# Transformer trunk with two mixers and two product-key expert layers

A Trainium2 kernel in Tile, and a series of changes to it. Each change is traced through the code, then its result is given.

A 256-token trunk runs an even mixer (attention and retention heads), a gated odd mixer and two `peer` layers, each phase ending in a `Norm` or `Final`. `Stream` loads weights through eight `raw` slots; weights that are not used whole are split into an fp32r part by ScalarE and a bf16 remainder by VectorE or GpSimd, a few sources ahead of the matmuls. `peer` uses the rows of `HG` from 48 on as scratch (`scr`) for top-16 selection, whose pieces a credit-based `Pump` emits between matmul trips, while the dense loop writes `HG` row by row. 160 tokens take the dense path over all experts and 96 take `Gather`, which fetches rows by the indices in `IG` and weighs them by the gate weights there. The framework derives the waits from tile accesses in code order, so a read is ordered after the writes emitted before it.

## The inputs

The reference program's inputs, by name, type and shape:

~~~text
x: float32 [1, 256, 1024]
norm_mix: float32 [2, 1024]
norm_ffn: float32 [2, 1024]
even_w_in: float32 [1, 1024, 3584]
even_w_out: float32 [1, 1024, 1024]
odd_w_in: float32 [1, 1024, 3072]
odd_conv: float32 [1, 3, 1024]
odd_w_out: float32 [1, 1024, 1024]
peer_w_q: float32 [2, 1024, 2048]
peer_sub_keys: float32 [2, 8, 2, 128, 128]
peer_u: float32 [2, 16384, 1024]
peer_v: float32 [2, 16384, 1024]
final_norm: float32 [1024]
~~~

## The kernel

This version passes the check below. Parts that the changes do not touch are left out, as marked.

~~~python
from contextlib import ExitStack
import numpy as np
import concourse.bass as bass
import concourse.tile as tile
from concourse import mybir
from concourse._compat import with_exitstack
F32 = mybir.dt.float32
F32R = mybir.dt.float32r
BF16 = mybir.dt.bfloat16
U32 = mybir.dt.uint32
AF = mybir.ActivationFunctionType
OP = mybir.AluOpType
AX = mybir.AxisListType
PSUM = bass.MemoryType.PSUM
P = 128
S = 256
D = 1024
ND = D // P
EPS = 1e-6
HD = 128
SCALE = HD ** -0.5
NH = 4
PH = 8
NK = 128
TK = 16
NPAIR = 2 * PH
NEG = -3.0e38
WIDTHS = [TK // (a + 1) for a in range(TK)]
STARTS = [sum(WIDTHS[:a]) for a in range(TK)]
NC = sum(WIDTHS)
TG = 96
TD = S - TG
STEPS = TG
SUB = 32
RAW = 8
ROWS = 2
MORE = 4
GT = 4
SCR = 48
NG = TD // GT
C_ID = 0
C_IO = C_ID + P
C_ST = C_IO + P
C_DS = C_ST + TK
C_IB = C_DS + TK
C_SEL = C_IB + TK
C_N = C_SEL + 3 * P
M_COS = 0
M_SIN = M_COS + 2 * HD
M_MASK = M_SIN + 2 * HD
M_DEC = M_MASK + 3 * P
M_N = M_DEC + NH * 3 * P
def shape_constants():
    c = np.zeros((P, C_N), np.float32)
    c[:, C_ID:C_ID + P] = np.eye(P)
    c[:, C_IO:C_IO + P] = np.arange(P)[None, :]
    c[:, C_ST:C_ST + TK] = np.array(STARTS)[None, :]
    c[:, C_DS:C_DS + TK] = np.diff(np.array([0] + STARTS))[None, :]
    c[:, C_IB:C_IB + TK] = np.arange(TK)[None, :]
    for q in range(3):
        for p in range(TG):
            c[p, C_SEL + q * P + p] = 1.0
        for r in range(SUB):
            c[TG + r, C_SEL + q * P + q * SUB + r] = 1.0
    m = np.zeros((P, M_N), np.float32)
    half = HD // 2
# ... lines 67 to 78 left out
    m[:, M_MASK + 2 * P:M_MASK + 3 * P] = diag
    for h in range(NH):
        lg = np.log(1.0 - 2.0 ** (-5.0 - h))
        d0 = idx[None, :] - idx[:, None]
        dg = np.where(d0 >= 0, np.exp(lg * np.maximum(d0, 0)), 0.0) * SCALE
        off = np.exp(lg * (d0 + P)) * SCALE
        b = M_DEC + h * 3 * P
        m[:, b:b + P] = dg
        m[:, b + P:b + 2 * P] = off
        m[:, b + 2 * P:b + 3 * P] = dg
    return c, m
class Stream:
    SPLIT = 2
    def __init__(self, ctx, tc, srcs):
        self.nc = tc.nc
        self.srcs = srcs
        self.raw_pool = ctx.enter_context(tc.tile_pool(name="wraw", bufs=RAW))
        self.hi_pool = ctx.enter_context(tc.tile_pool(name="whi", bufs=3))
        self.lo_pool = ctx.enter_context(tc.tile_pool(name="wlo", bufs=3))
        self.raw = {}
        self.part = {}
        self.nl = 0
        self.ns = 0
        self.nu = 0
    def _load(self):
        i = self.nl
        self.nl += 1
        t = self.raw_pool.tile([P, D], F32, tag="raw", name=f"raw{i}")
        self.nc.sync.dma_start(t, self.srcs[i][0])
        self.raw[i] = t
    def whole(self, i):
        return self.srcs[i][1] is None
    def _split(self):
        i = self.ns
        self.ns += 1
        if self.whole(i):
            return
        t = self.raw.pop(i)
        hi = self.hi_pool.tile([P, D], F32R, tag="hi", name=f"hi{i}")
        lo = self.lo_pool.tile([P, D], BF16, tag="lo", name=f"lo{i}")
        self.nc.scalar.copy(hi, t)
        eng = self.nc.gpsimd if self.srcs[i][1] else self.nc.vector
        eng.tensor_tensor(lo, t, hi.bitcast(F32), OP.subtract)
        self.part[i] = (hi, lo)
    def free(self, i):
        return i < 0 or (i < self.nu if self.whole(i) else i < self.ns)
    def ahead(self, extra=0):
        n = len(self.srcs)
        while True:
            if self.nl < n and self.free(self.nl - RAW):
                self._load()
            elif self.ns < min(n, self.nu + extra + self.SPLIT) and self.ns < self.nl:
                self._split()
            else:
                return
    def next(self, ahead=True):
        if ahead:
            self.ahead(1)
        i = self.nu
        self.nu += 1
        if self.whole(i):
            self.ns = max(self.ns, i + 1)
            return self.raw.pop(i)
        return self.part.pop(i)
@with_exitstack
def trunk_kernel(ctx, tc, x, small, cst, mcst, ew_in, ew_out, ow_in, ow_out, wq, keys, pu, pv, pun, gains, out):
    nc = tc.nc
    v = nc.vector
    act = nc.scalar
    gp = nc.gpsimd
    pe = nc.tensor
    pers = ctx.enter_context(tc.tile_pool(name="pers", bufs=1))
    ps_acc = ctx.enter_context(tc.tile_pool(name="ps_acc", bufs=1, space=PSUM))
    ps_hid = ctx.enter_context(tc.tile_pool(name="ps_hid", bufs=2, space=PSUM))
    ps_side = ctx.enter_context(tc.tile_pool(name="ps_side", bufs=2, space=PSUM))
    GORD = [0, 1, 3, 4, 5, 6, 2]
    srcs = []
    for g in GORD:
        srcs += [(ew_in[g * 4 + q], len(srcs) + q not in (0, 1, 3)) for q in range(4)]
    EC = [4, 5, 6, 7, 0, 1, 2, 3]
    srcs += [(ew_out[c], i % 2 == 0 and i < 6) for i, c in enumerate(EC)]
    def peer_srcs(l):
        r = [(wq[l, f], f not in (1, 2)) for f in range(NPAIR)]
        r += [(pu[l, i], None) for i in range(NK)]
        r += [(pv[l, i], None) for i in range(NK)]
        return r
    srcs += peer_srcs(0)
    OF = [b * ND + k for k in range(ND) for b in (1, 2, 0)]
    srcs += [(ow_in[f], i not in (1, 2) and i % 4 != 3) for i, f in enumerate(OF)]
    srcs += [(ow_out[c], c % 2 == 0 and c < 6) for c in range(ND)]
    srcs += peer_srcs(1)
    h = pers.tile([P, 2, D], F32, tag="h", name="h")
    C = pers.tile([P, C_N], F32, tag="cst", name="cst")
    G = pers.tile([P, 3 * ND], F32, tag="small", name="small")
    ident = C[:, C_ID:C_ID + P]
    iota = C[:, C_IO:C_IO + P]
    Xb = pers.tile([P, ND, S], BF16, tag="xb", name="xb")
    XF = pers.tile([P, ND, TD], F32, tag="xf", name="xf")
    XG = pers.tile([P, 2, D], F32, tag="xg", name="xg")
    IG = pers.tile([P, 2, TG], F32, tag="ig", name="ig")
    xv = {}
    st = Stream(ctx, tc, srcs)
    def hid_tile(name):
        return ps_hid.tile([P, 512], F32, tag="hid", name=name)
    def side_tile(name):
        return ps_side.tile([P, 512], F32, tag="side", name=name)
    def acc_tile(n, name):
        return ps_acc.tile([P, 512], F32, tag=f"acc{n}", name=name)
    uid = [0]
    def nm(s):
        uid[0] += 1
        return f"{s}{uid[0]}"
    def u_tile(A2, Ab, mid=None, first=False, ps=None):
        hi, lo = st.next()
        if ps is None:
            ps = hid_tile(nm("hid"))
        def one(k, s_):
            pe.matmul(ps[:, :S], hi[:, k * P:(k + 1) * P], A2[:, k, s_, :], start=k == 0 and s_ == 0, stop=False)
        if first:
# ... lines 198 to 237 left out
    def rsqrt_of(pool, ssq, n, dim):
        ms = pool.tile([P, n], F32, tag="rs_ms", name=nm("ms"))
        y = pool.tile([P, n], F32, tag="rs_y", name=nm("y"))
        t = pool.tile([P, n], F32, tag="rs_t", name=nm("t"))
# ... lines 242 to 249 left out
    Z = pers.tile([P, S], BF16, tag="z", name="z")
    def busy(n):
        ps = hid_tile(nm("busy"))
        for _ in range(n):
            pe.matmul(ps[:, :S], Z[:, :P], Z, start=True, stop=True)
    def new_x2():
        xv["x2"] = pers.tile([P, ND, 2, S], F32R, tag="x2", name=nm("x2"))
    class Norm:
        def __init__(self, pool, gi):
            self.gi = gi
            self.pool = pool
            self.ffn = gi in (1, 3)
            self.xs = pool.tile([P, 2, D], F32, tag="xs", name=nm("xs"))
            self.w = pool.tile([P, 2, 8], F32, tag="nw", name=nm("nw"))
            self.ps = {}
        def warm(self):
            self.g = self.pool.tile([P, D], F32, tag="gain", name=nm("gain"))
            nc.sync.dma_start(self.g, gains[self.gi])
            v.memset(self.w[:, 0, 7:8], 1.0)
            act.activation(self.w[:, 0, 6:7], self.w[:, 0, 7:8], AF.Sqrt)
        def square(self, a, junk):
            th, ch = a // 2, a % 2
            c = slice(ch * 512, (ch + 1) * 512)
            act.activation(junk, h[:, th, c], AF.Square, accum_out=self.w[:, th, ch:ch + 1])
            gp.tensor_tensor(self.xs[:, th, c], h[:, th, c], self.g[:, c], OP.mult)
        def mean0(self, th):
            w = [self.w[:, th, i:i + 1] for i in range(8)]
            v.tensor_scalar(w[2], w[0], 1.0 / D, EPS, op0=OP.mult, op1=OP.add)
        def rstd(self, th):
# ... lines 279 to 286 left out
            ]
        def scale(self, th, qs, engs):
            r = self.w[:, th, 4:5]
            for (c0, c1), e in zip(qs, engs):
                x = self.xs[:, th, c0:c1]
                if e is v:
                    v.tensor_scalar(x, x, r, None, op0=OP.mult)
                else:
                    act.activation(x, x, AF.Copy, scale=r)
        def transpose(self, th, half):
            ps = side_tile(nm("xt")) if th == 0 else acc_tile(half, nm("xt"))
            for k in range(4):
                kk = half * 4 + k
                pe.transpose(ps[:, k * P:(k + 1) * P], self.xs[:, th, kk * P:(kk + 1) * P], ident)
            self.ps[th, half] = ps.rearrange("p (k t) -> p k t", k=4)
        def at(self, th, half):
            return slice(half * 4, half * 4 + 4), slice(th * P, (th + 1) * P)
        def high(self, th, half):
            k, t = self.at(th, half)
            act.copy(xv["x2"][:, k, 0, t], self.ps[th, half])
# ... lines 307 to 315 left out
        def short(self, th, half, eng):
            k, t = self.at(th, half)
            (act.copy if eng is act else eng.tensor_copy)(Xb[:, k, t], xv["x2"][:, k, 0, t].bitcast(F32))
# ... lines 319 to 331 left out
        def done(self, a, junk):
            self.halves(a, junk)
            if a == 3:
                self.finish()
# ... lines 336 to 362 left out
        def finish(self):
# ... lines 364 to 386 left out
            if self.ffn:
                for q in range(2):
                    gp.tensor_copy(XG[:TG, q, :], self.xs[:TG, 0, :])
                    gp.dma_start(XG[TG:, q, :], self.xs[q * SUB:(q + 1) * SUB, 0, :])
    class Final(Norm):
        def done(self, a, junk):
            self.halves(a, junk)
            if a == 3:
                for ch in range(2):
                    self.store(0, ch)
                run(self.rstd(1))
                for ch in range(2):
                    c = ch * 512
                    self.scale(1, [(c, c + 288), (c + 288, c + 512)], [v, act])
                    self.store(1, ch)
        def store(self, th, ch):
            c = slice(ch * 512, (ch + 1) * 512)
            nc.sync.dma_start(out[th, :, c], self.xs[:, th, c])
    def run(fs):
        for f in fs:
            f()
    class Pump:
        def __init__(self):
            self.q = []
            self.credit = 0.0
        def add(self, *fs):
            self.q += [f if isinstance(f, tuple) else (1.0, f) for f in fs]
        def run(self, budget):
            self.credit = min(self.credit + budget, 2 * budget)
            while self.q and self.q[0][0] <= self.credit:
                c, f = self.q.pop(0)
                self.credit -= c
                if f is not None:
                    f()
            if not self.q:
                self.credit = 0.0
        def flush(self):
            while self.q:
                f = self.q.pop(0)[1]
                if f is not None:
                    f()
    def split_act(c2, cb, k, src, t):
        act.copy(c2[:, k, 0, t], src)
        v.tensor_tensor(c2[:, k, 1, t], src, c2[:, k, 0, t].bitcast(F32), OP.subtract)
        gp.tensor_copy(cb[:, k, t], c2[:, k, 0, t].bitcast(F32))
    def even_mixer(gi):
        with tc.tile_pool(name=nm("mix"), bufs=1) as mp, tc.tile_pool(name=nm("mix2"), bufs=2) as mp2:
            M = mp.tile([P, M_N], F32, tag="mcst", name="mcst")
            nc.sync.dma_start(M[:, :M_MASK], mcst[:, :M_MASK])
            c2 = mp.tile([P, ND, 2, S], F32R, tag="c2", name="c2e")
            cb = mp.tile([P, ND, S], BF16, tag="cb", name="cbe")
            tr = {n: mp.tile([P, NH, S], F32, tag=f"tr{n}", name=f"tr{n}") for n in (0, 1, 3, 4)}
            nat = {n: mp.tile([P, 2, 512], F32, tag=f"nat{n}", name=f"nat{n}") for n in (2, 5, 6)}
            pT = {}
            pump = Pump()
            def rope(g, gacc, th):
                def f():
                    accs = gacc[g]
                    t1 = mp2.tile([P, NH, HD], F32, tag="rt1", name=nm("rt1"))
                    t2 = mp2.tile([P, NH, HD], F32, tag="rt2", name=nm("rt2"))
                    a = accs[th].rearrange("p (h d) -> p h d", h=NH)
                    co = M[:, M_COS + th * HD:M_COS + (th + 1) * HD]
                    si = M[:, M_SIN + th * HD:M_SIN + (th + 1) * HD]
                    hf = HD // 2
                    v.tensor_tensor(t1, a, co[:, None, :].to_broadcast([P, NH, HD]), OP.mult)
                    v.tensor_tensor(t2[:, :, :hf], a[:, :, hf:], si[:, None, :hf].to_broadcast([P, NH, hf]), OP.mult)
                    v.tensor_tensor(t2[:, :, hf:], a[:, :, :hf], si[:, None, hf:].to_broadcast([P, NH, hf]), OP.mult)
                    v.tensor_tensor(t1, t1, t2, OP.add)
                    roped[(g, th)] = t1
                return f
            roped = {}
            def rope_tr(g, th):
                def f():
                    src = roped.pop((g, th))
                    ps = side_tile(nm("rtr"))
                    for hh in range(NH):
                        pe.transpose(ps[:, hh * P:(hh + 1) * P], src[:, hh, :], ident)
                    act.copy(tr[g][:, :, th * P:(th + 1) * P], ps.rearrange("p (h t) -> p h t", h=NH))
                return f
            probs = {}
            def moba_scores(hh):
                def f():
                    q, k = tr[0][:, hh, :], tr[1][:, hh, :]
                    ps = side_tile(nm("ms"))
                    pe.matmul(ps[:, 0:P], q[:, 0:P], k[:, 0:P], start=True, stop=True)
                    pe.matmul(ps[:, P:3 * P], q[:, P:S], k, start=True, stop=True)
                    sb = mp2.tile([P, 3 * P], F32, tag="msb", name=nm("msb"), bufs=4)
                    w = mp2.tile([P, 8], F32, tag="mw", name=nm("mw"))
                    v.tensor_tensor(sb, ps[:, :3 * P], M[:, M_MASK:M_MASK + 3 * P], OP.add)
                    rg_ = [slice(0, P), slice(P, 3 * P)]
                    for th in range(2):
                        v.tensor_reduce(w[:, th:th + 1], sb[:, rg_[th]], axis=AX.X, op=OP.max)
                    v.tensor_scalar(w[:, 2:4], w[:, 0:2], -SCALE, None, op0=OP.mult)
                    for th in range(2):
                        act.activation(sb[:, rg_[th]], sb[:, rg_[th]], AF.Exp, bias=w[:, 2 + th:3 + th], scale=SCALE,
                                       accum_out=w[:, 4 + th:5 + th])
                    v.reciprocal(w[:, 6:8], w[:, 4:6])
                    for th in range(2):
                        v.tensor_scalar(sb[:, rg_[th]], sb[:, rg_[th]], w[:, 6 + th:7 + th], None, op0=OP.mult)
                    probs[hh] = sb
                return f
            def moba_tr(hh):
                def f():
                    sb = probs.pop(hh)
                    ps = side_tile(nm("mt"))
                    for b in range(3):
                        pe.transpose(ps[:, b * P:(b + 1) * P], sb[:, b * P:(b + 1) * P], ident)
                    t = mp.tile([P, 3 * P], F32, tag=f"pT{hh}", name=nm("pT"))
                    act.copy(t, ps[:, :3 * P])
                    pT[hh] = t
                return f
            def moba_av(hh):
                def f():
                    t = pT[hh]
                    c = slice(hh * HD, (hh + 1) * HD)
                    ps = side_tile(nm("av"))
                    pe.matmul(ps[:, 0:P], nat[2][:, 0, c], t[:, 0:P], start=True, stop=True)
                    pe.matmul(ps[:, P:S], nat[2][:, 0, c], t[:, P:S], start=True, stop=False)
                    pe.matmul(ps[:, P:S], nat[2][:, 1, c], t[:, S:3 * P], start=False, stop=True)
                    split_act(c2, cb, hh, ps[:, :S], slice(0, S))
                return f
            rT = {}
            def ret_scores(hh):
                def f():
                    q, k = tr[3][:, hh, :], tr[4][:, hh, :]
                    ps = side_tile(nm("rs"))
                    pe.matmul(ps[:, 0:S], k[:, 0:P], q, start=True, stop=True)
                    pe.matmul(ps[:, S:3 * P], k[:, P:S], q[:, P:S], start=True, stop=True)
                    t = mp.tile([P, 3 * P], F32, tag=f"rT{hh}", name=nm("rT"))
                    v.tensor_tensor(t, ps[:, :3 * P], M[:, M_DEC + hh * 3 * P:M_DEC + (hh + 1) * 3 * P], OP.mult)
                    rT[hh] = t
                return f
            ro = mp.tile([P, 2, 512], F32, tag="ro", name="ro")
            rss = mp.tile([P, 2, NH], F32, tag="rss", name="rss")
            def ret_av(hh):
                def f():
                    t = rT[hh]
                    c = slice(hh * HD, (hh + 1) * HD)
                    ps = side_tile(nm("rv"))
                    pe.matmul(ps[:, 0:P], t[:, 0:P], nat[5][:, 0, c], start=True, stop=True)
                    pe.matmul(ps[:, P:S], t[:, P:S], nat[5][:, 0, c], start=True, stop=False)
                    pe.matmul(ps[:, P:S], t[:, S:3 * P], nat[5][:, 1, c], start=False, stop=True)
                    act.copy(ro[:, :, c], ps[:, :S].rearrange("p (a d) -> p a d", a=2))
                    for th in range(2):
                        j = mp2.tile([P, HD], F32, tag="rj", name=nm("rj"))
                        v.scalar_tensor_tensor(j, ro[:, th, c], 1.0, ro[:, th, c], op0=OP.mult, op1=OP.mult,
                                               accum_out=rss[:, th, hh:hh + 1])
                return f
            def ret_norm():
                r = rsqrt_of(mp, rss.rearrange("p a h -> p (a h)"), 2 * NH, HD)
                for th in range(2):
                    for hh in range(NH):
                        c = slice(hh * HD, (hh + 1) * HD)
                        v.scalar_tensor_tensor(ro[:, th, c], ro[:, th, c], r[:, th * NH + hh:th * NH + hh + 1],
                                               nat[6][:, th, c], op0=OP.mult, op1=OP.mult)
            def ret_tr(hh):
                def f():
                    ps = side_tile(nm("rt"))
                    for th in range(2):
                        pe.transpose(ps[:, th * P:(th + 1) * P], ro[:, th, hh * HD:(hh + 1) * HD], ident)
                    split_act(c2, cb, NH + hh, ps[:, :S], slice(0, S))
                return f
            def evac(g, gacc, fn):
                def f():
                    for th in range(2):
                        if th == 0 and g == 2:
                            v.tensor_copy(nat[g][:, th, :], gacc[g][th])
                        else:
                            act.activation(nat[g][:, th, :], gacc[g][th], fn)
                return f
            gacc = {}
            steps = {i: [] for i in range(28)}
            def at(i, *fs):
                steps[i] += fs
            at(2, lambda: nc.sync.dma_start(M[:, M_MASK:], mcst[:, M_MASK:]))
            for i, *fs in (
                    (3, rope(0, gacc, 0), rope(0, gacc, 1)),
                    (5, rope_tr(0, 0)),
                    (6, rope_tr(0, 1)),
                    (7, rope(1, gacc, 0), rope(1, gacc, 1)),
                    (9, rope_tr(1, 0), rope_tr(1, 1)),
                    (10, moba_scores(0)),
                    (11, rope(3, gacc, 0)),
                    (12, moba_scores(1), moba_tr(0)),
                    (13, rope(3, gacc, 1)),
                    (14, moba_scores(2), moba_tr(1), rope_tr(3, 0)),
                    (15, rope(4, gacc, 0)),
                    (16, moba_scores(3), moba_tr(2)),
                    (17, rope(4, gacc, 1), rope_tr(3, 1), rope_tr(4, 0)),
                    (18, moba_tr(3)),
                    (19, rope_tr(4, 1), evac(5, gacc, AF.Copy)),
                    (20, ret_scores(0), ret_scores(1)),
                    (21, ret_scores(2), ret_scores(3)),
                    (22, ret_av(0), ret_av(1)),
                    (23, ret_av(2), ret_av(3), evac(6, gacc, AF.Silu)),
                    (24, ret_norm),
                    (26, ret_tr(0), ret_tr(1)),
                    (27, evac(2, gacc, AF.Copy), ret_tr(2), ret_tr(3))):
                at(i, *fs)
            for n, g in enumerate(GORD):
                gacc[g] = accs = [acc_tile((1 - n % 2) * 2 + th, nm("ea")) for th in range(2)]
                for q in range(4):
                    w = st.next()
                    todo = []
                    for d in range(2):
                        p = (xv["x2"][:, 2 * q + d, 0, :], xv["x2"][:, 2 * q + d, 1, :], Xb[:, 2 * q + d, :])
                        todo += [v_mm(w, p, accs[th], th, d, q + d == 0, q + d == 4) for th in range(2)]
                    if n + q == 0:
                        for m in range(3):
                            run([t[m] for t in todo])
                    else:
                        for t in todo:
                            run(t)
                    run(steps[n * 4 + q])
            for i in range(NH):
                pump.add(moba_av(i))
            norm = Norm(mp, gi)
            def each(i):
                if i == 2:
                    norm.warm()
                if i:
                    pump.run(2)
            def part(i):
                c = EC[i]
                return c2[:, c, 0, :], c2[:, c, 1, :], cb[:, c, :]
            v_phase(ND, part, each, norm.done)
    def odd_mixer(gi):
        with tc.tile_pool(name=nm("mix"), bufs=1) as mp, tc.tile_pool(name=nm("mix2"), bufs=2) as mp2:
            c2 = mp.tile([P, ND, 2, S], F32R, tag="c2", name="c2o")
            cb = mp.tile([P, ND, S], BF16, tag="cb", name="cbo")
            us = [mp.tile([P, S + 2], F32, tag=f"u{i}", name=f"u{i}") for i in range(2)]
            for u in us:
                v.memset(u[:, 0:2], 0.0)
            for k in range(ND):
# ... lines 621 to 623 left out
                cg = mp2.tile([P, S], F32, tag="cg", name=nm("cg"))
                act.copy(cg, ps[:, :S])
                ps = u_tile(xv["x2"], Xb)
                v.tensor_tensor(u[:, 2:], ps[:, :S], cg, OP.mult)
                y = mp2.tile([P, S], F32, tag="y", name=nm("y"))
# ... lines 629 to 632 left out
                z = mp2.tile([P, S], F32, tag="z", name=nm("z"))
# ... lines 634 to 636 left out
            def each(i):
                if i == 2:
                    norm.warm()
            v_phase(ND, lambda c: (c2[:, c, 0, :], c2[:, c, 1, :], cb[:, c, :]), each, norm.done)
    class Gather:
        TOTAL = 2 * STEPS
        def __init__(self, pool):
            few = pool.tile([P, ROWS, D], F32, tag="grow", name=nm("grow"))
            self.rows = [few[:, i, :] for i in range(ROWS)]
            self.acc = [pool.tile([P, D], F32, tag=f"gacc{q}", name=nm("gacc")) for q in range(3)]
            self.hid = pool.tile([P, STEPS], F32, tag="ghid", name=nm("ghid"))
# ... lines 648 to 652 left out
        def widen(self):
            t = pers.tile([P, MORE, D], F32, tag="x2", name=nm("rows"))
            self.rows += [t[:, i, :] for i in range(MORE)]
        def row(self, s_):
            return self.rows[s_] if s_ < ROWS else self.rows[s_ % (ROWS + MORE)]
        def issue(self):
            while (self.i < self.TOTAL and (self.i < self.known or self.known == STEPS)
                   and self.i < self.c + len(self.rows)):
                s_ = self.i
                self.i += 1
                table = pun if s_ < STEPS else pv.rearrange("l i p d -> (l i p) d")
                gp.indirect_dma_start(self.row(s_), None, table,
                                      bass.IndirectOffsetOnAxis(IG[:, 0, s_ % STEPS:s_ % STEPS + 1].bitcast(U32), 0))
        def consume(self):
# ... lines 667 to 671 left out
            if s_ < STEPS:
# ... lines 673 to 675 left out
                if j % SUB == SUB - 1:
                    c = slice(q * SUB, (q + 1) * SUB)
                    act.activation(self.hid[:, c], self.hid[:, c], AF.Gelu)
                    v.tensor_tensor(self.hid[:, c], self.hid[:, c], IG[:, 1, c], OP.mult)
            elif j % SUB == 0:
                v.tensor_scalar(self.acc[q], r, w, None, op0=OP.mult)
            else:
                v.scalar_tensor_tensor(self.acc[q], r, w, self.acc[q], op0=OP.mult, op1=OP.add)
            self.c += 1
        def step(self):
            self.credit += self.rate
            while self.credit >= 1.0 and self.c < self.i:
                self.credit -= 1.0
                self.consume()
                self.issue()
            self.credit = min(self.credit, 3.0)
    def peer(l, gi):
        with tc.tile_pool(name=nm("hg"), bufs=1) as hp:
            HG = hp.tile([P, NK, TD], F32, tag="hg", name=nm("hg"))
            flat = HG.rearrange("p i t -> p (i t)")
            off = [SCR * TD]
            def scr(n):
                o = off[0]
                off[0] += n
                assert off[0] <= NK * TD
                return flat[:, o:o + n]
            skT = scr(NPAIR * NK)
            SC = [scr(NPAIR * NK) for _ in range(2)]
            hk = PH // 2 * TK * TK
            m1, m2 = SC[0][:, :hk], SC[1][:, :hk]
            qT = [scr(S) for _ in range(2)]
            V = [scr(NPAIR * TK) for _ in range(2)]
            IU = [scr(NPAIR * TK) for _ in range(2)]
            IF = [scr(NPAIR * TK) for _ in range(2)]
            cand = [scr(PH * NC) for _ in range(2)]
            dI = [scr(PH * TK) for _ in range(2)]
            top = scr(2 * PH * TK)
            PU = [scr(PH * TK) for _ in range(2)]
            PF = [scr(PH * TK) for _ in range(2)]
            r1 = [scr(PH * TK) for _ in range(2)]
            r2 = [scr(PH * TK) for _ in range(2)]
            bb = scr(PH * TK)
            gw = scr(2 * PH * TK)
            gs = scr(2 * PH)
            ga = Gather(hp)
            ex = scr(2 * PH * TK).rearrange("p (s k) -> p s k", s=2)
            upool = ExitStack()
            p2 = upool.enter_context(tc.tile_pool(name=nm("up"), bufs=2))
            idxT = p2.tile([P, 3, TD], F32, tag="idxT", name=nm("idxT"), bufs=1)
            nc.sync.dma_start(skT, keys[l])
            pump = Pump()
            def top16(todo):
                for val, _, s_ in todo:
                    v.max(val[:, :8], s_)
                for val, idx, s_ in todo:
                    v.max_index(idx[:, :8].bitcast(U32), val[:, :8], s_)
                for val, _, s_ in todo:
                    v.match_replace(s_, in_to_replace=val[:, :8], in_values=s_, imm_value=NEG)
                for val, _, s_ in todo:
                    v.max(val[:, 8:], s_)
                for val, idx, s_ in todo:
                    v.max_index(idx[:, 8:].bitcast(U32), val[:, 8:], s_)
            def scores(f):
                ps = side_tile(nm("sc"))
                for th in range(2):
                    pe.matmul(ps[:, th * NK:(th + 1) * NK], qT[f % 2][:, th * P:(th + 1) * P],
                              skT[:, f * NK:(f + 1) * NK], start=True, stop=True)
                for th in range(2):
                    act.copy(SC[th][:, f * NK:(f + 1) * NK], ps[:, th * NK:(th + 1) * NK])
            def stage1(th, f0, f1):
                def g():
                    top16([(V[th][:, f * TK:(f + 1) * TK], IU[th][:, f * TK:(f + 1) * TK],
                            SC[th][:, f * NK:(f + 1) * NK]) for f in range(f0, f1)])
                return g
            HH = PH // 2
            def stage2_build(th, hf):
                def g():
                    hs = slice(hf * HH, (hf + 1) * HH)
                    n = NPAIR * TK // 2
                    v.tensor_copy(IF[th][:, hf * n:(hf + 1) * n], IU[th][:, hf * n:(hf + 1) * n].bitcast(U32))
                    vv = V[th].rearrange("p (h s k) -> p h s k", h=PH, s=2)[:, hs]
                    cc = cand[th].rearrange("p (h n) -> p h n", h=PH)[:, hs]
                    for a in range(TK // 2):
                        w = WIDTHS[a]
                        v.tensor_tensor(cc[:, :, STARTS[a]:STARTS[a] + w],
                                        vv[:, :, 0, a:a + 1].to_broadcast([P, HH, w]), vv[:, :, 1, 0:w], OP.add)
                    mid = TK // 2
                    v.tensor_tensor(cc[:, :, STARTS[mid]:], vv[:, :, 0, mid:],
                                    vv[:, :, 1, 0:1].to_broadcast([P, HH, mid]), OP.add)
                return g
            def stage2_top(th, h0, h1):
                def g():
                    todo = []
                    for hh in range(h0, h1):
                        o = hh * TK
                        to = th * PH * TK + o
                        todo.append((top[:, to:to + TK], PU[th][:, o:o + TK], cand[th][:, hh * NC:(hh + 1) * NC]))
                    top16(todo)
                return g
            n4 = [P, HH, TK, TK]
            def c4(o):
                return C[:, None, None, o:o + TK].to_broadcast(n4)
            M1 = m1.rearrange("p (h k a) -> p h k a", h=HH, k=TK)
            M2 = m2.rearrange("p (h k a) -> p h k a", h=HH, k=TK)
            def extract(th, hf):
                hs = slice(hf * HH, (hf + 1) * HH)
                ii = IF[th].rearrange("p (h s k) -> p h s k", h=PH, s=2)[:, hs]
                def of(t):
                    return t.rearrange("p (h k) -> p h k", h=PH)[:, hs]
                dd, pf, b3 = of(dI[th]), of(PF[th]), of(bb)
                def f0():
                    v.tensor_copy(pf, of(PU[th].bitcast(U32)))
                    v.tensor_copy(dd[:, :, 0:1], ii[:, :, 0, 0:1])
                    v.tensor_tensor(dd[:, :, 1:], ii[:, :, 0, 1:], ii[:, :, 0, :TK - 1], OP.subtract)
# ... lines 790 to 801 left out
            def gates(th):
                n = PH * TK
                t3 = top[:, th * n:(th + 1) * n].rearrange("p (h k) -> p h k", k=TK)
                g3 = gw[:, th * n:(th + 1) * n].rearrange("p (h k) -> p h k", k=TK)
                v.tensor_tensor(g3, t3, t3[:, :, 0:1].to_broadcast([P, PH, TK]), OP.subtract)
            def gates_exp(th):
                n = PH * TK
                act.activation(gw[:, th * n:(th + 1) * n], gw[:, th * n:(th + 1) * n], AF.Exp)
            def gates_norm(th):
                n = PH * TK
                g3 = gw[:, th * n:(th + 1) * n].rearrange("p (h k) -> p h k", k=TK)
                s1 = gs[:, th * PH:(th + 1) * PH]
                v.tensor_reduce(s1, g3, axis=AX.X, op=OP.add)
                v.reciprocal(s1, s1)
                v.tensor_tensor(g3, g3, s1[:, :, None].to_broadcast([P, PH, TK]), OP.mult)
            def spread(w, src, hf):
                if hf == 0:
                    for q in range(3):
                        gp.dma_start(IG[TG:, w, q * SUB:(q + 1) * SUB], src[q * SUB:(q + 1) * SUB, :SUB])
                    v.tensor_copy(IG[:TG, w, :SUB], src[:TG, SUB:2 * SUB])
                else:
                    v.tensor_copy(IG[:TG, w, SUB:], src[:TG, 2 * SUB:])
            def places(hf):
                c = slice(hf * 2 * SUB, (hf + 1) * 2 * SUB)
                v.tensor_scalar(ex[:TG, 0, c], r1[0][:TG, c], float(NK), float(l * NK * NK), op0=OP.mult, op1=OP.add)
                v.tensor_tensor(ex[:TG, 1, c].bitcast(U32), ex[:TG, 0, c], r2[0][:TG, c], OP.add)
                spread(0, ex[:, 1, :], hf)
                ga.known = STEPS if hf else SUB
                ga.issue()
            def shares():
                for hf in range(2):
                    spread(1, gw[:, :PH * TK], hf)
# ... lines 834 to 842 left out
            def chain(th, hf):
                pump.add((1.0, stage2_build(th, hf)))
                pump.add(*[(2.2, stage2_top(th, a, a + 2)) for a in range(hf * HH, (hf + 1) * HH, 2)])
                pump.add(*extract(th, hf))
            for f in range(NPAIR):
                ps = u_tile(xv["x2"], Xb, first=f == 0)
                act.copy(qT[f % 2], ps[:, :S])
                if f:
                    scores(f - 1)
                    pump.add((1.35, stage1(0, f - 1, f)))
                    if f <= HH * 2:
                        pump.add((1.35, stage1(1, f - 1, f)))
                    if f == HH * 2:
                        chain(0, 0)
                        pump.add((0.6, lambda: places(0)))
                pump.run(3.2)
            ga.widen()
            ga.issue()
            def after_first():
                scores(NPAIR - 1)
                pump.add((1.35, stage1(0, NPAIR - 1, NPAIR)))
                chain(0, 1)
                pump.add((0.3, lambda: gates(0)), (0.6, lambda: places(1)))
                pump.add(*[(2.7, stage1(1, f, f + 2)) for f in range(HH * 2, NPAIR, 2)])
                pump.add((0.0, lambda: gates_exp(0)))
                chain(1, 0)
                pump.add((0.6, lambda: gates_norm(0)), (0.3, shares))
                chain(1, 1)
                pump.add((0.3, lambda: gates(1)), (3.0, None), (0.0, lambda: gates_exp(1)), (3.0, None),
                         (0.6, lambda: gates_norm(1)), (3.0, None), (3.0, None), (0.5, idx_tr), (3.0, None))
            ohs = {}
            def onehots(g):
                A = p2.tile([P, GT, P], F32, tag="ohA", name=nm("ohA"), bufs=2)
                B = p2.tile([P, GT, P], F32, tag="ohB", name=nm("ohB"), bufs=2)
                for j in range(GT):
                    t = g * GT + j
                    v.tensor_scalar(B[:, j], iota, idxT[:, 1, t:t + 1], None, op0=OP.is_equal)
                    v.tensor_scalar(A[:, j], iota, idxT[:, 0, t:t + 1], idxT[:, 2, t:t + 1],
                                    op0=OP.is_equal, op1=OP.mult)
                ohs[g] = (A, B)
            def g_mm(g):
                A, B = ohs.pop(g)
                ps = acc_tile(2 + g % 2, nm("G")) if g % 4 < 2 else side_tile(nm("G"))
                for j in range(GT):
                    pe.matmul(ps[:, j * P:(j + 1) * P], B[:, j, :], A[:, j, :], start=True, stop=True)
                return ps
            def g_put(g, ps, n):
                t = slice(g * GT, (g + 1) * GT)
                src = ps.rearrange("p (t i) -> p i t", t=GT)
                if n < NK:
                    act.copy(HG[:, n:, t], src[:, n:, :])
                if n:
                    v.tensor_tensor(HG[:, :n, t], src[:, :n, :], HG[:, :n, t], OP.mult)
            gst = {"g": -1, "credit": 0.0, "rate": 0.0}
            def slot(n):
                g = gst["g"]
                if g < 0 or g >= NG:
                    return
                gst["credit"] += gst["rate"]
                if gst["credit"] < 1.0:
                    return
                gst["credit"] -= 1.0
                ps = g_mm(g)
                if g + 2 < NG:
                    onehots(g + 2)
                g_put(g, ps, n)
                gst["g"] = g + 1
            def dense_u(i):
                w = st.next()
                ps = acc_tile(i % 4, nm("hid")) if i % 4 < 2 else hid_tile(nm("hid"))
                for k in range(ND):
                    pe.matmul(ps[:, :TD], w[:, k * P:(k + 1) * P], XF[:, k, :], start=k == 0, stop=k == ND - 1)
                    if k == ND // 2 - 1:
                        slot(i)
                return ps
            for i in range(NK):
                ps = dense_u(i)
                if i == 0:
                    after_first()
                if i == NK - 1:
                    gst["rate"] = 1.0
                    while gst["g"] < NG:
                        slot(i)
                T = max(gst["g"], 0) * GT
                if T < TD:
                    act.activation(HG[:, i, T:], ps[:, T:TD], AF.Gelu)
                if T > 0:
                    act.activation(ps[:, :T], ps[:, :T], AF.Gelu)
                    v.tensor_tensor(HG[:, i, :T], ps[:, :T], HG[:, i, :T], OP.mult)
                slot(i + 1)
                if gst["g"] < 0:
                    if i == SCR - 2:
                        pump.flush()
                    if pump.q:
                        pump.run(1.5)
                    else:
                        gst["g"] = 0
                        gst["rate"] = NG / (2.0 * (NK - 4 - i))
                        onehots(0)
                        onehots(1)
                ga.rate = 0.7
                ga.step()
            upool.close()
            vpool = ExitStack()
            npool = vpool.enter_context(tc.tile_pool(name=nm("np"), bufs=1))
            norm = Norm(npool, gi) if gi < 4 else Final(npool, gi)
            OT = XG.rearrange("p q d -> p (q d)")[:, :ND * S].rearrange("p (b t) -> p b t", b=ND)
            zeroed = []
            ga.rate = (ga.TOTAL - ga.c) / (NK - 4.0)
            accs = [acc_tile(b, nm("vo")) for b in range(3)]
            for i in range(NK):
                if i == NK - 8:
                    norm.warm()
                w = st.next()
                for b in range(ND):
                    o = (b % 3) * TD
                    pe.matmul(accs[b // 3][:, o:o + TD], w[:, b * P:(b + 1) * P], HG[:, i, :],
                              start=i == 0 and b % 3 == 0, stop=i == NK - 1, skip_group_check=True)
                ga.step()
                if ga.c >= STEPS and not zeroed:
                    zeroed.append(v.memset(OT[:, :, :TG], 0.0))
            while ga.c < ga.TOTAL:
                ga.consume()
            fq = [acc_tile(3, nm("fq")), hid_tile(nm("fq")), hid_tile(nm("fq")), side_tile(nm("fq"))]
            for a in range(2):
# ... lines 968 to 983 left out
    with tc.manual_schedule():
        with tc.tile_pool(name="first", bufs=1) as fp:
# ... lines 986 to 1001 left out
def kernel(**inputs):
# ... lines 1003 to 1005 left out
    def ct(t):
        return np.ascontiguousarray(t)
# ... lines 1008 to 1028 left out
    args = [nc.dram_tensor(n, t.shape, mybir.dt.from_np(t.dtype), kind="ExternalInput").ap() for n, t in arrays.items()]
    o = nc.dram_tensor("out", (2, P, D), F32, kind="ExternalOutput").ap()
# ... lines 1031 to 1035 left out
~~~

## The check

Each version is built for the chip and then run in the instruction-level simulator with its race detector on. The run must end, and the outputs must be finite and agree with the reference within bounds. A version can fail by a data race (a PSUM bank conflict among them), a semaphore race, a deadlock, NaN or inf, wrong values, a read of memory that it has not written, or a refusal by the build. The simulator fills memory that was never written with NaN and refuses most reads of bytes that still belong to an earlier tile. Tile gives a tile its slot at its first write; tiles of one tag take their slots in the order in which the code first writes them, while other ready work may be reordered; a deadlock over slots is found when the kernel is built.

## Change 1, to the kernel above

~~~diff
--- before.py
+++ after.py
@@ -722,7 +722,8 @@
             upool = ExitStack()
             p2 = upool.enter_context(tc.tile_pool(name=nm("up"), bufs=2))
             idxT = p2.tile([P, 3, TD], F32, tag="idxT", name=nm("idxT"), bufs=1)
-            nc.sync.dma_start(skT, keys[l])
+            for c in (slice(0, 4 * NK), slice(4 * NK, NPAIR * NK)):
+                gp.dma_start(skT[:, c], keys[l][:, c])
             pump = Pump()
             def top16(todo):
                 for val, _, s_ in todo:
~~~

The change replaces the single sync-queue load of `skT` with two `gp.dma_start` loads, one for its first 512 columns and one for the rest. Two things are to be checked: whether every matmul in `scores` reads its columns of `skT` only after the load that covers them has landed, and whether no work that must finish before the bytes of `HG` are free stands behind these loads in the gpsimd queue.

`skT` is `scr(NPAIR * NK)`, 2048 columns. The slices are 0 to 511 and 512 to 2047, and `keys[l][:, c]` takes the same columns of the source. `scores(f)` reads columns 128f to 128f + 127, so f = 0 to 3 fall in the first load, f = 4 to 15 in the second, and none straddles 512. Both loads are emitted before the loop over `NPAIR`, so each matmul waits for the completion of the load that wrote its columns. The replaced sync load could not cast, as the Trainium skill's DMA page states, so the dtypes already agree.

The bytes of `HG` may still belong to mixer tiles. Their GpSimd users, such as the copies and `gp.dma_start(XG[TG:, q, :], ...)` in `finish`, are emitted inside the mixer and stand ahead of the loads. The mixer's matmuls take pairs that `_split` emitted before `next` popped them. Behind the loads come later `wq` splits, `ga.issue()` and `spread`, which free no mixer tile. The wait on those bytes points backwards only and ends.

Verdict: it passes the check.

Result: the version passed the check.

## Change 2, on top of change 1

This one passes the check and is taken as given; later changes start from it.

~~~diff
--- before.py
+++ after.py
@@ -151,11 +151,11 @@
     ps_acc = ctx.enter_context(tc.tile_pool(name="ps_acc", bufs=1, space=PSUM))
     ps_hid = ctx.enter_context(tc.tile_pool(name="ps_hid", bufs=2, space=PSUM))
     ps_side = ctx.enter_context(tc.tile_pool(name="ps_side", bufs=2, space=PSUM))
-    GORD = [0, 1, 3, 4, 5, 6, 2]
+    GORD = [0, 1, 3, 4, 2, 5, 6]
     srcs = []
     for g in GORD:
         srcs += [(ew_in[g * 4 + q], len(srcs) + q not in (0, 1, 3)) for q in range(4)]
-    EC = [4, 5, 6, 7, 0, 1, 2, 3]
+    EC = [0, 1, 2, 3, 4, 5, 6, 7]
     srcs += [(ew_out[c], i % 2 == 0 and i < 6) for i, c in enumerate(EC)]
     def peer_srcs(l):
         r = [(wq[l, f], f not in (1, 2)) for f in range(NPAIR)]
@@ -412,7 +412,7 @@
         def add(self, *fs):
             self.q += [f if isinstance(f, tuple) else (1.0, f) for f in fs]
         def run(self, budget):
-            self.credit = min(self.credit + budget, 2 * budget)
+            self.credit = min(self.credit + budget, max(2 * budget, 3.0))
             while self.q and self.q[0][0] <= self.credit:
                 c, f = self.q.pop(0)
                 self.credit -= c
@@ -438,7 +438,6 @@
             tr = {n: mp.tile([P, NH, S], F32, tag=f"tr{n}", name=f"tr{n}") for n in (0, 1, 3, 4)}
             nat = {n: mp.tile([P, 2, 512], F32, tag=f"nat{n}", name=f"nat{n}") for n in (2, 5, 6)}
             pT = {}
-            pump = Pump()
             def rope(g, gacc, th):
                 def f():
                     accs = gacc[g]
@@ -574,14 +573,15 @@
                     (16, moba_scores(3), moba_tr(2)),
                     (17, rope(4, gacc, 1), rope_tr(3, 1), rope_tr(4, 0)),
                     (18, moba_tr(3)),
-                    (19, rope_tr(4, 1), evac(5, gacc, AF.Copy)),
-                    (20, ret_scores(0), ret_scores(1)),
-                    (21, ret_scores(2), ret_scores(3)),
-                    (22, ret_av(0), ret_av(1)),
-                    (23, ret_av(2), ret_av(3), evac(6, gacc, AF.Silu)),
-                    (24, ret_norm),
-                    (26, ret_tr(0), ret_tr(1)),
-                    (27, evac(2, gacc, AF.Copy), ret_tr(2), ret_tr(3))):
+                    (19, rope_tr(4, 1), evac(2, gacc, AF.Copy)),
+                    (20, moba_av(0), ret_scores(0)),
+                    (21, moba_av(1), ret_scores(1)),
+                    (22, moba_av(2), ret_scores(2)),
+                    (23, moba_av(3), ret_scores(3), evac(5, gacc, AF.Copy)),
+                    (24, ret_av(0)),
+                    (25, ret_av(1), ret_av(2)),
+                    (26, ret_av(3)),
+                    (27, evac(6, gacc, AF.Silu))):
                 at(i, *fs)
             for n, g in enumerate(GORD):
                 gacc[g] = accs = [acc_tile((1 - n % 2) * 2 + th, nm("ea")) for th in range(2)]
@@ -598,14 +598,12 @@
                         for t in todo:
                             run(t)
                     run(steps[n * 4 + q])
-            for i in range(NH):
-                pump.add(moba_av(i))
             norm = Norm(mp, gi)
+            late = {0: [ret_norm], 2: [ret_tr(0)], 3: [ret_tr(1), ret_tr(2)], 4: [ret_tr(3)]}
             def each(i):
                 if i == 2:
                     norm.warm()
-                if i:
-                    pump.run(2)
+                run(late.get(i, []))
             def part(i):
                 c = EC[i]
                 return c2[:, c, 0, :], c2[:, c, 1, :], cb[:, c, :]
@@ -700,10 +698,16 @@
                 assert off[0] <= NK * TD
                 return flat[:, o:o + n]
             skT = scr(NPAIR * NK)
-            SC = [scr(NPAIR * NK) for _ in range(2)]
-            hk = PH // 2 * TK * TK
-            m1, m2 = SC[0][:, :hk], SC[1][:, :hk]
             qT = [scr(S) for _ in range(2)]
+            hk = NPAIR // 2 * NK
+            SC = [[None, scr(hk)] for _ in range(2)]
+            first_late = off[0] // TD
+            for s_ in SC:
+                s_[0] = scr(hk)
+            m1, m2 = SC[0][0], SC[1][0]
+            def sc(th, f):
+                o = f % PH * NK
+                return SC[th][f // PH][:, o:o + NK]
             V = [scr(NPAIR * TK) for _ in range(2)]
             IU = [scr(NPAIR * TK) for _ in range(2)]
             IF = [scr(NPAIR * TK) for _ in range(2)]
@@ -742,11 +746,11 @@
                     pe.matmul(ps[:, th * NK:(th + 1) * NK], qT[f % 2][:, th * P:(th + 1) * P],
                               skT[:, f * NK:(f + 1) * NK], start=True, stop=True)
                 for th in range(2):
-                    act.copy(SC[th][:, f * NK:(f + 1) * NK], ps[:, th * NK:(th + 1) * NK])
+                    act.copy(sc(th, f), ps[:, th * NK:(th + 1) * NK])
             def stage1(th, f0, f1):
                 def g():
                     top16([(V[th][:, f * TK:(f + 1) * TK], IU[th][:, f * TK:(f + 1) * TK],
-                            SC[th][:, f * NK:(f + 1) * NK]) for f in range(f0, f1)])
+                            sc(th, f)) for f in range(f0, f1)])
                 return g
             HH = PH // 2
             def stage2_build(th, hf):
@@ -932,10 +936,10 @@
                     v.tensor_tensor(HG[:, i, :T], ps[:, :T], HG[:, i, :T], OP.mult)
                 slot(i + 1)
                 if gst["g"] < 0:
-                    if i == SCR - 2:
+                    if i == first_late - 2:
                         pump.flush()
                     if pump.q:
-                        pump.run(1.5)
+                        pump.run(1.3)
                     else:
                         gst["g"] = 0
                         gst["rate"] = NG / (2.0 * (NK - 4 - i))
~~~

## Change 3, on top of change 2

~~~diff
--- before.py
+++ after.py
@@ -412,7 +412,7 @@
         def add(self, *fs):
             self.q += [f if isinstance(f, tuple) else (1.0, f) for f in fs]
         def run(self, budget):
-            self.credit = min(self.credit + budget, max(2 * budget, 3.0))
+            self.credit = min(self.credit + budget, 2 * budget)
             while self.q and self.q[0][0] <= self.credit:
                 c, f = self.q.pop(0)
                 self.credit -= c
~~~

The change drops the floor of 3.0 from the cap on `Pump.credit`, leaving the cap at twice the budget of the call. Two things are to be checked: whether every entry queued in `pump` has a cost that the capped credit can reach under `pump.run(1.3)`, and whether the `stage1` reads of `SC[1][1]` are issued before the dense loop writes those `HG` rows.

`pump.run(1.3)` now caps `credit` at 2.6. `after_first` queues four entries `(2.7, stage1(1, f, f + 2))`, and `run` pops only while `self.q[0][0] <= self.credit`. The first of them can never be paid for, so it and everything behind it stay until `pump.flush()`. `first_late` is 12288 // 160 = 76, so the flush comes in trip 74.

`SC[1][1]` occupies columns 11264 to 12287 of `flat`, which are rows 70 to 76. By the flush, trips 70 to 74 have written their `HG` rows over it, so `stage1` would rank activations instead of scores. That is one fault.

An earlier one is met first. `shares`, which fills `IG[:, 1, :]` through `spread(1, ...)`, is queued behind the blocked entries. `places(0)` is queued ahead of them and sets `ga.known` to 32. `ga.step()` then consumes at 0.7 a trip, so 32 consumes need at most 46 trips; even a start twenty trips in gets there before trip 74. The 32nd multiplies `self.hid[:, c]` by `IG[:, 1, c]`, which in the first `peer` is unwritten memory.

Verdict: it reads memory that it has not written, or goes out of bounds.

Result: the version read memory that it had not written, or went out of bounds.

~~~text
RuntimeError: Attempt to read data for sbuf tensor ig_73 (id: 12) accessed memory that's uninitialized
~~~

## Change 4, on top of change 2

~~~diff
--- before.py
+++ after.py
@@ -44,7 +44,8 @@
 C_DS = C_ST + TK
 C_IB = C_DS + TK
 C_SEL = C_IB + TK
-C_N = C_SEL + 3 * P
+C_ONE = C_SEL + 3 * P
+C_N = C_ONE + 1
 M_COS = 0
 M_SIN = M_COS + 2 * HD
 M_MASK = M_SIN + 2 * HD
@@ -54,6 +55,7 @@
     c = np.zeros((P, C_N), np.float32)
     c[:, C_ID:C_ID + P] = np.eye(P)
     c[:, C_IO:C_IO + P] = np.arange(P)[None, :]
+    c[:, C_ONE] = 1.0
     c[:, C_ST:C_ST + TK] = np.array(STARTS)[None, :]
     c[:, C_DS:C_DS + TK] = np.diff(np.array([0] + STARTS))[None, :]
     c[:, C_IB:C_IB + TK] = np.arange(TK)[None, :]
@@ -104,7 +106,8 @@
         i = self.nl
         self.nl += 1
         t = self.raw_pool.tile([P, D], F32, tag="raw", name=f"raw{i}")
-        self.nc.sync.dma_start(t, self.srcs[i][0])
+        src = self.srcs[i]
+        (self.nc.scalar if len(src) > 2 and src[2] else self.nc.sync).dma_start(t, src[0])
         self.raw[i] = t
     def whole(self, i):
         return self.srcs[i][1] is None
@@ -160,7 +163,7 @@
     def peer_srcs(l):
         r = [(wq[l, f], f not in (1, 2)) for f in range(NPAIR)]
         r += [(pu[l, i], None) for i in range(NK)]
-        r += [(pv[l, i], None) for i in range(NK)]
+        r += [(pv[l, i], None, i % 2 == 1) for i in range(NK)]
         return r
     srcs += peer_srcs(0)
     OF = [b * ND + k for k in range(ND) for b in (1, 2, 0)]
@@ -881,7 +884,10 @@
                 B = p2.tile([P, GT, P], F32, tag="ohB", name=nm("ohB"), bufs=2)
                 for j in range(GT):
                     t = g * GT + j
-                    v.tensor_scalar(B[:, j], iota, idxT[:, 1, t:t + 1], None, op0=OP.is_equal)
+                    act.activation(B[:, j], iota, AF.Abs, bias=idxT[:, 1, t:t + 1], scale=-1.0)
+                act.activation(B, B, AF.Relu, bias=C[:, C_ONE:C_ONE + 1], scale=-1.0)
+                for j in range(GT):
+                    t = g * GT + j
                     v.tensor_scalar(A[:, j], iota, idxT[:, 0, t:t + 1], idxT[:, 2, t:t + 1],
                                     op0=OP.is_equal, op1=OP.mult)
                 ohs[g] = (A, B)
@@ -939,13 +945,13 @@
                     if i == first_late - 2:
                         pump.flush()
                     if pump.q:
-                        pump.run(1.3)
+                        pump.run(1.6)
                     else:
                         gst["g"] = 0
                         gst["rate"] = NG / (2.0 * (NK - 4 - i))
                         onehots(0)
                         onehots(1)
-                ga.rate = 0.7
+                ga.rate = 0.7 if gst["g"] < 0 else 0.95
                 ga.step()
             upool.close()
             vpool = ExitStack()
~~~

The change builds `B` with two kinds of ScalarE activation, moves odd `pv` loads to the scalar queue, and raises the pump and gather rates. Two things are to be checked: whether `B` is an exact one-hot of `idxT[:, 1]` with `C[:, C_ONE]` loaded beforehand, and whether the loads and `B` writes in the scalar queue wait on nothing that is queued behind them there.

`AF.Abs` with `scale=-1.0` and `bias=idxT[:, 1, t:t + 1]` gives |index − p| for p = 0 to 127. The replaced `is_equal` matched the same operands, so the indices are whole numbers and the difference is exact. Relu with scale −1.0 and bias 1 maps 0 to 1, 1 to 0 and larger values to 0. `c[:, C_ONE]` is 1.0, and array and tile `C` both have `C_N` columns, so a load of the whole array, in the lines left out, brings it with `iota`. `B` is the old one-hot.

With `RAW` = 8, the load of a `pv` source k is emitted once `free(k - 8)` holds; source k - 8 is used whole, and its matmuls were emitted before this `next`. Their PSUM tiles wait on readers emitted earlier still. `onehots(g + 2)` rewrites a `B` after `g_mm(g)` has been emitted. Every wait in the scalar queue points backwards, so no circle forms.

The pump's cap is 3.2 against 3.0, and its budget is larger, so scratch reads and `shares` come no later. The rate 0.95 starts only at `gst["g"]` >= 0, with `pump.q` empty and `IG` filled.

Verdict: it passes the check.

Result: the version passed the check.

## Change 5, on top of change 2

~~~diff
--- before.py
+++ after.py
@@ -155,7 +155,7 @@
     srcs = []
     for g in GORD:
         srcs += [(ew_in[g * 4 + q], len(srcs) + q not in (0, 1, 3)) for q in range(4)]
-    EC = [0, 1, 2, 3, 4, 5, 6, 7]
+    EC = [4, 5, 6, 7, 0, 1, 2, 3]
     srcs += [(ew_out[c], i % 2 == 0 and i < 6) for i, c in enumerate(EC)]
     def peer_srcs(l):
         r = [(wq[l, f], f not in (1, 2)) for f in range(NPAIR)]
~~~

The change sets `EC` back to the order that takes chunks 4 to 7 first, for both the `ew_out` loads and `part`, and leaves `late` as it is. Two things are to be checked: whether the weights in `srcs` arrive in the order in which `part` pairs them with chunks, and whether `ret_tr` has written each chunk of `c2` and `cb` before `v_phase` reads it.

`srcs` appends `ew_out[c]` for `c` in `EC`, and `part(i)` returns chunk `EC[i]` of `c2` and `cb`. Both use the same list, so the first weight is `ew_out[4]` and the first chunk is 4. Weights and chunks stay paired.

`moba_av(hh)` writes chunk `hh` at steps 20 to 23, inside the group loop, so chunks 0 to 3 are ready before `v_phase`. `ret_tr(hh)` writes chunk `NH + hh`, and `late` holds it back: chunk 4 in `each(2)`, chunks 5 and 6 in `each(3)`, chunk 7 in `each(4)`. Even `ret_norm`, whose result they transpose, runs only in `each(0)`. The new order asks for chunks 4, 5, 6 and 7 at indices 0, 1, 2 and 3, and each of these comes before the call that writes its chunk.

A read is ordered only after writes already emitted, so `part(0)` has no writer of chunk 4 to wait for. `c2` is a tile of this mixer whose chunk 4 holds nothing yet, and the first output matmuls read unwritten memory there.

Verdict: it reads memory that it has not written, or goes out of bounds.

Result: the version read memory that it had not written, or went out of bounds.

~~~text
RuntimeError: Attempt to read data for sbuf tensor c2e_232 (id: 33) accessed memory that's uninitialized
~~~
